# A change to a kernel

A Trainium2 kernel in Tile. Each change is traced through the code before it is run; then its result is given, and at the end why.

## The inputs

From the reference program:

~~~python
D_MODEL = 1024
BATCH = 1
SEQ = 256
DEPTH = 4
GRID_W = 64
CTX_LEN = 256
N_MIXERS = 3
EPS = 1e-6
NEG_INF = -1e30
ROPE_BASE = 10000.0
ADA_STD = 0.02
A_HEADS = 16
A_KV_HEADS = 4
A_HEAD_DIM = 64
A_WINDOW = 128
A_BLOCK = 128
A_WIDTH = A_HEADS * A_HEAD_DIM
A_KV_WIDTH = A_KV_HEADS * A_HEAD_DIM
A_IN = 2 * A_WIDTH + 2 * A_KV_WIDTH
B_HEADS = 8
B_NOPE = 128
B_ROPE = 64
B_VDIM = 128
B_Q_RANK = 256
B_KV_RANK = 128
B_BLOCK = 128
B_WIDTH = B_HEADS * B_VDIM
B_IN = B_Q_RANK + B_KV_RANK + B_ROPE + B_WIDTH
C_HEADS = 4
C_QK_DIM = 128
C_V_DIM = 256
C_QK_WIDTH = C_HEADS * C_QK_DIM
C_WIDTH = C_HEADS * C_V_DIM
C_CONV = 5
C_CHUNK = 128
C_IN = 2 * C_QK_WIDTH + 3 * C_WIDTH + 4 * C_HEADS
F_BIAS = 3.0
DEPTH_2 = 1
ATTN_HEADS = 8
ATTN_HD = 64
ATTN_WIDTH = ATTN_HEADS * ATTN_HD
DILATED_PATTERNS = ((128, 1), (512, 4), (2048, 16))
ATTN_BLOCK = 128
DN_HEADS = 4
DN_KD = 128
DN_VD = 128
DN_QK_WIDTH = DN_HEADS * DN_KD
DN_V_WIDTH = DN_HEADS * DN_VD
CONV_K = 4
DN_CHUNK = 64
def setup_inputs(seed=0):
    out = dict(first_inputs(seed))
    for name, value in second_inputs(seed + 1).items():
        if name != "x":
            out[name + "_2"] = value
    return out
def setup_inputs(seed=0):
    import zlib
    import numpy as np
    out = dict(_drawn_inputs(seed))
    spreads = {}
    factors = {'l0_sink': 8.0,
     'l1_g_qa': 3.266,
     'l3_sink': 8.0,
     'norm1_w_2': 4.444,
     'dt_bias_2': 4.01,
     'dn_norm_w_2': 7.798,
     'b_router_2': 64.0,
     'b1_2': 64.0,
     'b2_2': 64.0,
     'norm2_w_2': 8.0}
    for name, (base, spread) in spreads.items():
        noise = np.random.default_rng([zlib.crc32(name.encode()), seed]).standard_normal(out[name].shape)
        drawn = base * np.exp(spread * noise) if base else spread * noise
        out[name] = jnp.asarray(drawn.astype(out[name].dtype))
    for name, factor in factors.items():
        out[name] = (out[name] * factor).astype(out[name].dtype)
    return out
~~~

## The kernel

This version passes the check below. Parts that the changes do not touch are left out, as marked.

~~~python
from contextlib import ExitStack
import numpy as np
import concourse.bass as bass
import concourse.tile as tile
from concourse import mybir
from concourse._compat import with_exitstack
F32 = mybir.dt.float32
F32R = mybir.dt.float32r
BF16 = mybir.dt.bfloat16
I32 = mybir.dt.int32
AF = mybir.ActivationFunctionType
ALU = mybir.AluOpType
AX = mybir.AxisListType
PSUM = bass.MemoryType.PSUM
# ... lines 15 to 36 left out
def tile_model(ctx: ExitStack, tc: tile.TileContext, A, out):
    nc = tc.nc
    V, S, G, T = nc.vector, nc.scalar, nc.gpsimd, nc.tensor
    const = ctx.enter_context(tc.tile_pool(name="const", bufs=1))
    dram = ctx.enter_context(tc.tile_pool(name="dram", bufs=1, space=bass.MemoryType.DRAM))
    ph1 = ctx.enter_context(ExitStack())
    def right(name, bufs):
        return ph1.enter_context(tc.tile_pool(name=name, bufs=bufs, side="right"))
# ... lines 45 to 52 left out
    ps = psst.enter_context(tc.tile_pool(name="ps", bufs=2, space=PSUM))
# ... lines 54 to 59 left out
    ident = cb[:, 0:128]
# ... lines 61 to 68 left out
    slots = const.tile([128, 64], F32, name="slots")
# ... lines 70 to 84 left out
        V.tensor_tensor(lo, src, hi, op=ALU.subtract)
# ... lines 86 to 99 left out
    def psum(tag, shape=(512,), rows=128, bufs=None):
        if len(shape) == 1:
            return ps.tile([rows, shape[0]], F32, name=tag, tag=tag, bufs=bufs)
        return ps.tile([rows, *shape], F32, name=tag, tag=tag, bufs=bufs)
    def mm(o, l, r, start=True, stop=True):
        return T.matmul(o, l, r, start=start, stop=stop)
    def evac(o, i):
        cnt[0] += 1
        if cnt[0] % 2:
            S.activation(o, i, AF.Copy)
        else:
            V.tensor_copy(o, i)
# ... lines 112 to 125 left out
        V.tensor_tensor(dst, th2, src, op=ALU.mult)
# ... lines 127 to 144 left out
    def quarters(p, ls, chs, start, stop):
        def prod(g):
            return mm(p[32 * g:32 * g + 32, :], ls[g // 2], chs[g // 2][:, g % 2, :], start, stop)
        first = prod(2)
        with tc.issue_after(first.ins), tc.high_priority():
# ... lines 150 to 177 left out
        V.tensor_tensor(m, p, brow, op=ALU.add)
# ... lines 179 to 183 left out
    def mod_cols(m, gpre, nj, pool=None):
        p = psum("ada", (4, 128), bufs=1)
        for q in range(4):
            T.transpose(p[:, q, :], m[:, q * 128:(q + 1) * 128], ident)
# ... lines 188 to 201 left out
    def gate_bcast(m, nj, pool, tag, bufs=None, ptag="t"):
        gs = []
        parts = halves(m)
        for j in range(nj):
            g = pool.tile([128, 1024], F32, name="gateb", tag=tag, bufs=bufs)
            for b in range(2):
                p = psum(ptag)
                spread(p, 128 + 2 * b + j, parts)
                evac(g[:, b * 512:(b + 1) * 512], p)
# ... lines 211 to 230 left out
        for hh in range(2):
# ... lines 232 to 238 left out
    def make_hT(a, b, t, hT):
# ... lines 240 to 242 left out
        for hh in range(2):
            p = psum("t", (4, 128))
            f = tmp.tile([128, 4, 128], F32, name="hf", tag="th")
            for q in range(4):
                k = hh * 4 + q
                T.transpose(p[:, q, :], xn[:, k * 128:(k + 1) * 128], ident)
# ... lines 249 to 265 left out
    def gate_proj(src, n, hT, nt):
# ... lines 267 to 270 left out
        for t in range(0, nt, 2):
# ... lines 272 to 276 left out
            evac(gr, pr)
            for q in range(2):
                T.transpose(p[:, t + q, :], gr[:, q * 128:(q + 1) * 128], ident[0:n, 0:n])
# ... lines 280 to 338 left out
        V.tensor_tensor(b, b, ropeS, op=ALU.mult)
# ... lines 340 to 343 left out
    def first_layer(lp, w_v, w_k):
# ... lines 345 to 347 left out
        def tokens(t):
            nc.sync.dma_start(x[t], A["xin"][t])
            xn = normalised(t, hT)
            for hh in range(2):
                p = psum("t", (4, 128))
                for q in range(4):
                    k = hh * 4 + q
                    T.transpose(p[:, q, :], xn[:, k * 128:(k + 1) * 128], ident)
                for q in range(2):
                    evac(xT[2 * hh + q][:, :, t * 128:(t + 1) * 128], p[:, 2 * q:2 * q + 2])
        def modulation(hh):
# ... lines 359 to 368 left out
            for q in range(4):
                T.transpose(p[:, q, :], m[:, q * 128:(q + 1) * 128], ident)
# ... lines 371 to 390 left out
        for hh in range(2):
# ... lines 392 to 405 left out
    def layer_a(i, need_ctx, hT):
        NQ = 512 if need_ctx else 256
        nj = 2 if need_ctx else 1
        with ExitStack() as st:
# ... lines 410 to 422 left out
            if i == 0:
                hT, pk, pv = first_layer(lp, w_v, w_k)
                nc.sync.dma_start(cr, A["crope"])
                for m in range(2):
                    evac(kTs[m], pk[m])
                for t in range(4):
                    evac(v[:, t, :], pv[t])
            else:
                wv, wk = w_v(), w_k()
            for a in range(2 if i else 0):
                for t in range(2 * a, 2 * a + 2):
                    p = psum("mm", (256,))
                    proj_t(p, t, wv, hT)
                    evac(v[:, t, :], p)
                sl = slice(256 * a, 256 * a + 256)
                for m in range(2):
                    p = psum("mm", (256,))
                    proj_f(p, wk[m], hT, sl)
                    evac(kTs[m][:, sl], p)
# ... lines 442 to 452 left out
            if i == 0:
                nc.sync.dma_start(slots, A["slots"])
            for t in range(8):
# ... lines 456 to 458 left out
                evac(qT, p)
# ... lines 460 to 470 left out
                for hf in range(2):
# ... lines 472 to 506 left out
                    for qt in range(2):
# ... lines 508 to 510 left out
                        for kb in range(4):
                            T.transpose(tp[:, kb, :], e[:, kb * 128:(kb + 1) * 128], ident)
                        evac(pT[:, :, qt * 128:(qt + 1) * 128], tp)
                    if need_ctx:
                        e = es_[ei + 2]
                        tp = psum("t", (4, 128))
                        for qt in range(2):
                            V.tensor_scalar(e[:, qt * 256:(qt + 1) * 256], e[:, qt * 256:(qt + 1) * 256],
                                            den[:, 4 * hf + 2 + qt:4 * hf + 3 + qt], None, ALU.mult)
                            for kb in range(2):
                                T.transpose(tp[:, 2 * kb + qt, :], e[:, qt * 256 + kb * 128:qt * 256 + (kb + 1) * 128], ident)
                        evac(pTc.rearrange("p a b -> p (a b)"), tp.rearrange("p a b -> p (a b)"))
# ... lines 523 to 558 left out
    def layer_b(i, hT):
        scale = 192.0 ** -0.5
        with ExitStack() as st:
# ... lines 562 to 577 left out
            def compress(part, t, w1):
# ... lines 579 to 594 left out
                for q in range(2):
                    T.transpose(tp[:, q, :], an[:, q * 128:(q + 1) * 128], ident)
# ... lines 597 to 620 left out
            for h in range(8):
                if h % 2 == 0:
                    uq = wsplit(A["l1_w_uq"][h // 2], (2, 384))
                    qs = []
                    for j in (2, 0, 1):
# ... lines 626 to 632 left out
                        evac(q, p)
# ... lines 634 to 640 left out
                    for j in range(2):
# ... lines 642 to 648 left out
                        evac(v, p)
# ... lines 650 to 656 left out
                for qt in range(2):
# ... lines 658 to 671 left out
                    for kb in range(4):
                        T.transpose(tp[:, kb, :], e[:, kb * 128:(kb + 1) * 128], ident)
                    evac(pT[:, :, sl], tp)
# ... lines 675 to 690 left out
                for qt in range(2):
                    V.tensor_scalar(e[:, qt * 256:(qt + 1) * 256], e[:, qt * 256:(qt + 1) * 256], rd2[:, qt:qt + 1], None, ALU.mult)
                    for kb in range(2):
                        T.transpose(tp[:, 2 * kb + qt, :], e[:, qt * 256 + kb * 128:qt * 256 + (kb + 1) * 128], ident)
                evac(pTc.rearrange("p a b -> p (a b)"), tp.rearrange("p a b -> p (a b)"))
# ... lines 696 to 711 left out
    def layer_c(i, hT):
        with ExitStack() as st:
# ... lines 714 to 724 left out
            def values(h):
# ... lines 726 to 728 left out
                for t in range(4):
                    p = psum("mm", (256,))
                    proj_t(p, t, wv, hT)
                    evac(va[:, t, 0:256], p)
# ... lines 733 to 760 left out
            for d in range(2):
                for t in range(4):
                    mm(pc[32 * d:32 * d + 32, t * 128:(t + 1) * 128], lf[:, d, t, :], tri[d])
                    mm(pu[32 * d:32 * d + 32, t * 128:(t + 1) * 128], ug[:, d, t, :], ident)
# ... lines 765 to 799 left out
            for q in range(4):
                tp = psum("t", (4, 64))
                for t in range(4):
                    T.transpose(tp[:, t, :], qr[q][:, t, :], ident[0:64, 0:64])
                evac(qc[:, q], tp)
# ... lines 805 to 808 left out
            V.tensor_tensor(adx, ident[0:64, 0:64].unsqueeze(2).to_broadcast([64, 64, 4]),
# ... lines 810 to 814 left out
            evac(alb.rearrange("p a b -> p (a b)"), p)
            for h in range(4):
# ... lines 817 to 840 left out
                for t in range(4):
                    T.transpose(tp[:, t, :], kT[:, t * 128:(t + 1) * 128], ident)
                evac(kt, tp)
# ... lines 844 to 847 left out
                evac(ST, ss)
                hs = lp.tile([128, 4, 256], F32, name="hs", tag="hs", bufs=1)
                for d in range(2):
# ... lines 851 to 861 left out
                    for j, t in enumerate(CHUNK_ORDER[d]):
# ... lines 863 to 869 left out
                        if j < 3:
# ... lines 871 to 877 left out
                            else:
                                evac(Cn, p3)
# ... lines 880 to 905 left out
                for j in range(2):
                    tp = psum("t", (4, 128))
                    for t in range(4):
                        T.transpose(tp[:, t, :], hs[:, t, j * 128:(j + 1) * 128], ident)
# ... lines 910 to 925 left out
    def mixer(hT):
        ring0 = ring_pool(0)
        with ExitStack() as st:
# ... lines 929 to 984 left out
            for h in range(4):
                for j in range(3):
# ... lines 987 to 998 left out
                    for t in range(2):
                        T.transpose(tp[:, t, :], th[:, 256 + t * 128:256 + (t + 1) * 128], ident)
                    evac(tok[j][:, :, h, :], tp)
                    pump(PM)
            for src, act in ((A["w_dz_2"], True), (A["w_av_2"], False)):
                for hh in range(2):
                    w = [wsplit(src[hh, c], (4, 256)) for c in range(2)]
                    for t in range(2):
# ... lines 1007 to 1011 left out
                        else:
                            evac(vat[:, t, hh], p)
# ... lines 1014 to 1037 left out
            for t in range(2):
# ... lines 1039 to 1049 left out
                for j, src in enumerate((k, kb, q, qd)):
                    tp = psum("t", (4, 128))
                    for h in range(4):
                        T.transpose(tp[:, h, :], src[:, h, :], ident)
# ... lines 1054 to 1056 left out
                    evac(f, tp)
# ... lines 1058 to 1065 left out
            idb = ident.unsqueeze(1).to_broadcast([128, 4, 128])
            for l in range(6):
                for t in range(2):
                    am = tmp.tile([128, 4, 128], F32, name="am", tag="th")
                    G.tensor_tensor(am, AT[:, t], lev[:, l].unsqueeze(1).to_broadcast([128, 4, 128]), op=ALU.mult)
                    if l == 0:
                        V.tensor_tensor(DT[:, t], idb, am, op=ALU.subtract)
                        p = psum("s", (4, 128))
                        for h in range(4):
                            T.transpose(p[:, h, :], DT[:, t, h, :], ident)
                        evac(Dm[:, t], p)
# ... lines 1077 to 1093 left out
            for t in range(2):
# ... lines 1095 to 1097 left out
                evac(u[:, t], p)
# ... lines 1099 to 1101 left out
                evac(wT[:, t], p)
            Sst = lp.tile([128, 4, 128], F32, name="Sst", tag="fT")
            vn = lp.tile([128, 2, 4, 128], F32, name="vn", tag="dec")
            for t in range(2):
                po = psum("o", (4, 128), bufs=1)
                for cc in range(2):
                    rs = slice(64 * cc, 64 * cc + 64)
                    first = t == 0 and cc == 0
                    if first:
# ... lines 1111 to 1116 left out
                    for h in range(4):
                        if not first:
                            mm(po[rs, h, :], qdT[:, t, h, rs], Sst[:, h, :], True, False)
                        mm(po[rs, h, :], inT[rs, t, h, rs], vn[rs, t, h, :], first, True)
# ... lines 1121 to 1125 left out
                    if first:
# ... lines 1127 to 1141 left out
                for h in range(4):
                    T.transpose(tp[:, h, :], zz[:, h, :], ident)
                V.tensor_scalar(mixT[1][:, :, t * 128:(t + 1) * 128], tp, smc("dnw"), None, ALU.mult)
            for pr in range(4):
                qk = []
                for j in range(2):
                    p = projT(A["w_aqk_2"][4 * j + pr])
                    y = lp.tile([128, 256], F32, name="aqk", tag=f"aqk{j}", bufs=1)
                    evac(y, p)
# ... lines 1151 to 1153 left out
                for hf in range(2):
                    h0 = 64 * hf
                    pT = lp.tile([128, 2, 256], F32, name="apT", tag="apT", bufs=2)
                    for t in range(2):
# ... lines 1158 to 1170 left out
                        for kb in range(t + 1):
                            T.transpose(tp[:, kb, :], e[:, kb * 128:(kb + 1) * 128], ident)
                        evac(pT[:, 0:t + 1, t * 128:(t + 1) * 128], tp[:, 0:t + 1, :])
# ... lines 1174 to 1180 left out
                evac(mixT[0][:, pr, :], o)
# ... lines 1182 to 1233 left out
    def ring_pool(i):
        return ctx.enter_context(tc.tile_pool(name=f"ring{i}", bufs=RING[i], reuse_waits="tile"))
# ... lines 1236 to 1241 left out
    def wload(at=[0]):
        e, c = order[at[0]]
        t = rings[at[0] % (SPLIT + sum(RING) + 4)].tile([128, 2048], F32, name="w", tag="w")
        at[0] += 1
# ... lines 1246 to 1270 left out
    def prepare():
# ... lines 1272 to 1274 left out
        for p in range(3):
            rs = slice(32 * p, 32 * p + 32)
            S.activation(sel[rs], ident[rs, rs], AF.Copy)
# ... lines 1278 to 1289 left out
    def gate_halves():
# ... lines 1291 to 1294 left out
        evac(g2, p)
    b1fs = []
    def begin_route():
# ... lines 1298 to 1302 left out
        for nm in ("pos", "gate"):
# ... lines 1304 to 1309 left out
        for q in range(4):
            rs = slice(32 * q, 32 * q + 32)
            S.activation(rt["id4"][rs], ident[rs, rs], AF.Copy)
# ... lines 1313 to 1317 left out
        V.tensor_tensor(w, w, a.to_broadcast([128, 8, 32]), op=ALU.mult)
# ... lines 1319 to 1326 left out
    def modulate(dst, src, ks):
        a, b = mods[5][0:2]
        for i, k in enumerate(ks):
            if k % 2:
                S.activation(dst[:, i, :], src[:, i, :], AF.Identity, scale=a[:, k], bias=b[:, k])
            else:
                V.tensor_scalar(dst[:, i, :], src[:, i, :], a[:, k], b[:, k], ALU.mult, ALU.add)
    def logits(t, k0, n, part, lg):
        tp = psum("t", (4, 128))[:, 0:n]
        for q in range(n):
            T.transpose(tp[:, q, :], x[t][:, (k0 + q) * 128:(k0 + q + 1) * 128], ident)
        f = tmp.tile([128, 4, 128], F32, name="xT", tag="rows", bufs=2)[:, 0:n]
        last = k0 + n == 8
        for q in range(0, n, 2):
            evac(f[:, q:q + 2], tp[:, q:q + 2])
        ahead = 8 if t == 0 else 6
        for q in range(n):
# ... lines 1344 to 1348 left out
            if k == ahead - 1:
                s = tmp.tile([128, 512], F32, name="rows", tag="rows", bufs=2)[:, 0:128]
                evac(s, part)
                mm(lg, s, rt["id4"], True, t == 0)
    def choose(t, p, r):
# ... lines 1354 to 1360 left out
        V.tensor_scalar(eq, l, top[:, 3:4], None, ALU.is_equal)
        V.reduce_sum(left, gr, axis=AX.X)
# ... lines 1363 to 1365 left out
        V.tensor_tensor(sel, gr, eq, op=ALU.add)
        rt["top"][t] = top
    def gates(t):
# ... lines 1369 to 1373 left out
        V.tensor_tensor(gr, gr, sel, op=ALU.mult)
        V.reduce_sum(left, gr, axis=AX.X)
        V.reciprocal(left, left)
        V.tensor_scalar(rt["gate"][:, t], gr, left, None, ALU.mult)
# ... lines 1378 to 1399 left out
    def places(t):
        pos, sel = rt["pos"], rt["sel"]
        tri, one = rt["cM"][:, 0:128], rt["cM"][:, 128:256]
# ... lines 1403 to 1406 left out
        V.scalar_tensor_tensor(pos[:, t], p, 1.0, sel[:, t], ALU.add, ALU.mult)
        V.tensor_scalar(pos[:, t], pos[:, t], -1.0, None, ALU.add)
        if t == 0:
            rt["P"] = new_P()
        for j in range(2):
            V.tensor_scalar(rt["P"][:, t, slices(j)], slots, pos[:, t, j:j + 1], None, ALU.is_equal)
# ... lines 1413 to 1417 left out
    def route():
        one, sel = rt["cM"][:, 128:256], rt["sel"]
        rt["pe"] = ctx.enter_context(tc.tile_pool(name="pe", bufs=1, space=PSUM, reuse_waits="tile"))
# ... lines 1421 to 1434 left out
        for i in range(4):
            modulate(x0[:, 2 * i:2 * i + 2], rt["px"][i], (2 * i, 2 * i + 1))
        gates(1)
        return rt["pos"], rt["gate"], num
    def experts(pos, gate, num):
        h = xc
        with ExitStack() as st:
            ep = st.enter_context(tc.tile_pool(name="ep", bufs=1, side="right", reuse_waits="tile"))
# ... lines 1443 to 1445 left out
            def add_b2():
                g2f = ep.tile([128, 1024], F32, name="g2f", tag="yeh")
                tmps = ep.tile([128, 1024], F32, name="tmps", tag="yel")
                for b in range(2):
                    p = gtile()
                    mm(p, ident[:, 64 * b:64 * b + 1].to_broadcast([128, 128]), g2)
                    evac(g2f[:, b * 512:(b + 1) * 512], p)
                g4, gT = [tmps[:, 512 * i:512 * i + 512].rearrange("p (a b) -> p a b", b=128) for i in range(2)]
                V.memset(g4, 0.0)
                for t in range(2):
                    tp = gtile()
                    for c in range(4):
                        V.tensor_copy(g4[:, c, 32 * c:32 * c + 32], gate[:, t])
                        T.transpose(tp[:, c * 128:(c + 1) * 128], g4[:, c], ident)
                    evac(gT.rearrange("p a b -> p (a b)"), tp)
                    for hh in range(2):
# ... lines 1462 to 1465 left out
                        w = ep.tile([128, 512], F32, name="gm", tag="gm")
                        V.tensor_tensor(w, py, g2f[:, sl], op=ALU.mult)
                        V.tensor_tensor(y[:, t, sl], y[:, t, sl], w, op=ALU.add)
            def onehots(P, e, s0=0):
                for t in range(2):
                    at = pos[:, t, e:e + 1]
                    if s0:
                        ats = ep.tile([128, 1], F32, name="ats", tag="ats")
                        V.tensor_scalar(ats, at, -float(s0), None, ALU.add)
                        at = ats
                    V.tensor_scalar(P[:, t], slots, at, None, ALU.is_equal)
            def gather(P, n, dst, ks, ps=None):
                w, first = n * 64, None
                step = min(512 // w, ks[1] - ks[0])
                for k0 in range(ks[0], ks[1], step):
                    p = (gtile() if ps is None else ps).rearrange("p (a b) -> p a b", b=w)
                    for t in range(2):
                        for k in range(k0, k0 + step):
                            i = mm(p[:, k - k0, :], h[:, t, k * 128:(k + 1) * 128], P[:, t, :], t == 0 and k == k0, t == 1 and k == k0 + step - 1)
                            first = first or i
                    modulate(dst[:, k0:k0 + step, :], p, range(k0, k0 + step))
                return first
            def transposed(P, dst):
                p = gtile()
                for t in range(2):
                    T.transpose(p[:, t * 128:(t + 1) * 128], P[:, t], ident)
                evac(dst, p[:, 0:256])
            def slot_gates(P, e, gs):
                p = gtile()
                for j in range(2):
                    for t in range(2):
                        for hh in range(2):
                            mm(p[64 * hh:64 * hh + 64, j:1 + j], P[:, t, slices(j)], gate[:, t, e + j:e + j + 1], t == 0, t == 1)
                V.tensor_copy(gs, p[:, 0:2])
            conds, umss = {}, [ep.tile([128, 3, 512], F32, name=f"ums{i}", tag=f"ums{i}") for i in range(2)]
            def count(e):
                conds[e] = nc.values_load(num[0:1, e:e + 1], min_val=0, max_val=256)
            def announce(after, label):
                with tc.issue_after(after.ins):
                    tc.mark_branch_hint_location(label, "LikelyTaken", [mybir.EngineType.PE])
            def up_proj(w1, hg, xs, k0=0, k1=8):
                for k in range(k0, k1):
                    for b in range(4):
                        i = mm(block(hg, b)[0], xs[:, k, :], w1[k][:, b * 512:(b + 1) * 512], False, k == 7)
                        if k == k0 and b == 0:
                            first = i
                return first
            def swiglu(gate, up, um, rs=slice(0, 128)):
                gm = ep.tile([128, 512], F32, name="gm", tag="gm")[rs]
                V.tensor_scalar(gm, gate, 7.0, None, ALU.min)
                S.activation(um, gm, AF.Sigmoid, scale=1.702)
                V.tensor_tensor(gm, gm, um, op=ALU.mult)
                V.tensor_scalar(um, up, -7.0, 7.0, ALU.max, ALU.min)
                V.scalar_tensor_tensor(um, um, 1.0, gm, ALU.add, ALU.mult)
            def act_T(um):
                tp = gtile()
                aT = ep.tile([128, 4, 128], F32, name="aT", tag="aT")
                for q in range(4):
                    T.transpose(tp[:, q * 128:(q + 1) * 128], um[:, q * 128:(q + 1) * 128], ident)
                evac(aT.rearrange("p a b -> p (a b)"), tp)
                return aT
            def down_proj(aT, e, gs, take):
                p = ytile()
                for kk in range(8):
                    for hh in range(2):
                        i = T.matmul(p[64 * hh:64 * hh + 64, :], aT[:, kk % 4, 64 * (kk // 4):64 * (kk // 4) + 64],
                                     w2_tile(e, kk, hh), start=kk == 0, stop=kk == 7)
                        if kk == hh == 0:
                            announce(i, f"down{e}")
                for hh in range(2):
                    sl = slice(hh * 512, (hh + 1) * 512)
                    rs = slice(64 * hh, 64 * hh + 64)
                    take(sl, p[rs, :], gs[rs], g2[rs])
                return i
            def scatter(gT, ye):
                for t in range(2):
                    for hh in range(2):
                        sl = slice(hh * 512, (hh + 1) * 512)
                        py = ytile()
                        for i, part in enumerate(ye):
                            mm(py, gT[:, t * 128:(t + 1) * 128], part[:, sl], i == 0, i == len(ye) - 1)
                        V.tensor_tensor(y[:, t, sl], y[:, t, sl], py, op=ALU.add)
            def new_P1():
                return ep.tile([128, 512], F32, name="P1", tag="gm")[:, 0:128].rearrange("p (a b) -> p a b", b=64)
            xs1 = ep.tile([128, 8, 64], F32, name="xs1")
            aT1 = xs1[:, 0:4]
            gT1 = xs1[:, 4:8].rearrange("p a b -> p (a b)")
            def half(g):
                return slice(64 * g, 64 * g + 64)
# ... lines 1555 to 1561 stand in the diff
                return up_proj(w1s[e], hgs[g], xs1[:, :, 32 * g:32 * g + 32], k0, k1)
# ... lines 1563 to 1572 stand in the diff
                        r = 64 * hh + 32 * (kk % 2)
                        i = mm(p[r:r + 32, :], aT1[:, kk % 4, 32 * (kk // 4):32 * (kk // 4) + 32],
# ... lines 1575 to 1591 stand in the diff
                    for hh in range(2):
                        sl = slice(hh * 512, (hh + 1) * 512)
                        py = ps[hh]
                        mm(py, gT1[half(hh), t * 128:(t + 1) * 128], ye1[half(hh)])
                        V.tensor_tensor(y[:, t, sl], y[:, t, sl], py, op=ALU.add)
                return first
            xq, gTs, Pq = {0: rt["x0"]}, {}, {0: rt["P"]}
            def prep(q, part):
                if part == 0:
                    Pq[q] = new_P()
                    for j in range(2):
                        onehots(Pq[q][:, :, slices(j)], 2 * q + j)
                    xq[q] = (ep if q % 2 else rt["pool"]).tile([128, 8, 128], F32, name="xq", tag="xq")
                gather(Pq[q], 2, xq[q], (4 * part, 4 * part + 4))
                if part == 1:
                    prepare_sum(q)
            def prepare_sum(q):
                gs = ep.tile([128, 2], F32, name="gsq", tag="gsq", bufs=2)
                slot_gates(Pq[q], 2 * q, gs)
                gTs[q] = (twice(30, F32R) if q == 15 else new_gT(F32R), gs)
                if q < 15:
                    transposed(Pq[q], gTs[q][0])
            def new_gT(dt):
                return ep.tile([128, 256], dt, name="gTq", tag="gTq", bufs=2)
            def twice(e, dt):
                P = new_P()
                for j in range(2):
                    onehots(P[:, :, slices(j)], e)
                gT = new_gT(dt)
                transposed(P, gT)
                return gT
            yes = {}
            def down(e, aT):
                last = e == 30
                if e % 2 == 0:
                    yes[e // 2] = [ep.tile([128, 1024], F32R, name=f"ye{nm}", tag=f"ye{nm}") for nm in ("h" if last else "hl")]
                ys = yes[e // 2]
                gs = gTs[e // 2][1]
                to = slices(e % 2)
                def take(sl, p, gs, g2):
                    w = ep.tile([128, 512], F32, name="gm", tag="gm")[to]
                    V.scalar_tensor_tensor(w, p, gs, g2, ALU.mult, ALU.mult)
                    two_parts(ys[0][to, sl], ys[0][64:128, sl] if last else ys[1][to, sl], w)
                while len(w2s.get(e, ())) < 4:
                    wload()
                return down_proj(aT, e, gs[:, e % 2:e % 2 + 1], take)
            def banks():
                return [pe.tile([128, 512], F32, name=f"hg{g}", tag=f"hg{g}") for g in range(2)]
            def down_others(e, hg=None):
                n, ums, ps = conds[e], umss[e % 2], banks()
                with tc.If(n > 64, label=f"down{e}"):
                    if hg is not None:
                        mm(hg[:, 0, 0:1], ident, ident[:, 0:1])
                    announce(down_more(e, 1, 0, ums[:, 0], ps), f"down{e}.1")
                    with tc.If(n > 96, label=f"down{e}.1"):
                        announce(down_more(e, 1, 1, ums[:, 0], ps), f"down{e}.2")
                        with tc.If(n > 128, label=f"down{e}.2"):
                            for j in (2, 3):
                                for g in range(2):
                                    down_more(e, j, g, ums[:, j - 1], ps)
# ... lines 1652 to 1658 stand in the diff
                        announce(up_more(e, ps, 1), f"up{e}.2")
# ... lines 1660 to 1666 stand in the diff
            def prepare_end():
                fr = ep.tile([1, 1024], F32, name="fr", tag="yeh")
                nc.sync.dma_start(fr, A["fnorm"])
                g2f = ep.tile([128, 1024], F32, name="g2f", tag="yel")
                fn = rt["pool"].tile([128, 1024], F32, name="fn", tag="xq")
                for hh in range(2):
                    sl = slice(hh * 512, (hh + 1) * 512)
                    p = gtile()
                    mm(p, ident[:, 64 * hh:64 * hh + 1].to_broadcast([128, 128]), g2)
                    evac(g2f[:, sl], p)
                    p = gtile()
                    mm(p, ident[0:1, 0:1].to_broadcast([1, 128]), fr[:, sl])
                    S.activation(fn[:, sl], p, AF.Copy, scale=32.0)
                return g2f, twice(31, F32), fn
            nxt = rt["hg"]
            for e in range(32):
                hg = nxt
                while len(w1s.get(e, ())) < 8:
                    wload()
                if e == 0:
                    count(0)
                up_others(e)
                up_proj(w1s[e], hg, xq[e // 2][:, :, slices(e % 2)])
                if e == 0:
                    prepare_sum(0)
                um = ep.tile([128, 512], F32, name="um", tag="um")
                swiglu(hg[:, 0], hg[:, 1], um)
                nxt = pe.tile([128, 2, 512], F32, name="hg", tag="hg") if e < 31 else None
                if e == 0:
                    aT = act_T(um)
                else:
                    last = down(e - 1, aT)
                    with tc.issue_after(last.ins):
                        aT = act_T(um)
                    down_others(e - 1, nxt)
                if e < 31:
                    count(e + 1)
                    i = bias(e + 1, nxt)
                    announce(i, f"up{e + 1}")
                    with tc.issue_after(i.ins):
                        if e < 30:
                            prep(e // 2 + 1, e % 2)
                        if e and e % 2 == 0:
                            scatter(gTs.pop(e // 2 - 1)[0], yes.pop(e // 2 - 1))
                if e:
                    if e == 20:
                        add_b2()
                    if e == 30:
                        ends = prepare_end()
            g30, gs = gTs.pop(15)
            g2f, gT, fn = ends
            few = ep.tile([128, 8], F32, name="few")
            ms = [few[:, 2 * t:2 * t + 2] for t in range(2)]
            yn = ep.tile([128, 2, 512], F32, name="yn", tag="xq")
            rs = [few[:, 4 + t:5 + t] for t in range(2)]
            def squares(t, hh):
                dump = ep.tile([128, 512], F32, name="fdump", tag="gm")
                S.activation(dump, y[:, t, hh * 512:(hh + 1) * 512], AF.Square, accum_out=ms[t][:, hh:hh + 1])
                if hh == 1:
                    rstd2(rs[t], ms[t])
            def times_fn(t):
                V.tensor_tensor(yn[:, t], y[:, t, 0:512], fn[:, 0:512], op=ALU.mult)
            while len(w2s.get(31, ())) < 4:
                wload()
            def prod(hh, kks, p):
                for kk in kks:
                    i = mm(p[half(kk % 2), :], aT[:, kk % 4, half(kk // 4)], w2_tile(31, kk, hh), kk < 2, kk > 5)
                return i.ins
            def finish(hh, ts):
                sl = slice(hh * 512, (hh + 1) * 512)
                for t in ts:
                    mm(sums[2 * hh + t], gT[:, t * 128:(t + 1) * 128], yl[:, hh], False, True)
                    i = V.tensor_tensor(y[:, t, sl], y[:, t, sl], sums[2 * hh + t], op=ALU.add)
                    if hh == 1:
                        squares(t, 1)
                return i.ins
            ps = [ytile() for _ in range(2)]
            prod(0, range(8), ps[0])
            hg = rt["pe"].tile([128, 2, 512], F32, name="hg", tag="hg")
            sums = [hg[:, 0], hg[:, 1], gtile(), gtile()]
# ... lines 1747 to 1749 left out
            yl = ep.tile([128, 2, 512], F32, name="yl", tag="yeh")
            V.scalar_tensor_tensor(yl[:, 0], ps[0], gs[:, 1:2], g2f[:, 0:512], ALU.mult, ALU.mult)
            i = prod(1, range(4), ps[1])
# ... lines 1753 to 1756 left out
            with tc.issue_after(prod(1, range(4, 8), ps[1])):
                finish(0, (1,))
            down_others(31)
            i = V.scalar_tensor_tensor(yl[:, 1], ps[1], gs[:, 1:2], g2f[:, 512:1024], ALU.mult, ALU.mult)
# ... lines 1761 to 1783 left out
def _consts():
    f = np.float32
    ident = np.eye(128, dtype=f)
# ... lines 1787 to 1790 left out
    ropeC = np.cos(ang)[:, idx].T.astype(f)
    ropeS = np.sin(ang)[:, idx].T.astype(f)
# ... lines 1793 to 1798 left out
    consts = np.concatenate([ident, selg], axis=1)
# ... lines 1800 to 1818 left out
    return {"consts": consts, "crope": crope, "maskA": maskA, "cC": cC, "cH": cH,
            "cM": np.concatenate([1 - ge, np.ones((128, 128), f)], axis=1),
            "slots": np.broadcast_to(np.arange(64).astype(f), (128, 64))}
def _layout(inp):
# ... lines 1823 to 1830 left out
    def cols(v):
        return v.reshape(-1, 128).T
# ... lines 1833 to 1867 left out
    for hh in range(2):
# ... lines 1869 to 1943 left out
~~~

## The check

Each version is built for the chip and then run in the instruction-level simulator with its race detector on. The run must end, and the outputs must be finite and agree with the reference within bounds. A version can fail by a data race, a semaphore race, a deadlock, NaN or inf, wrong values, a read of memory that it has not written, or a refusal by the build. The simulator fills memory that was never written with NaN and refuses most reads of bytes that still belong to an earlier tile. Tile gives a tile its slot at its first write; tiles of one tag take their slots in the order in which the code first writes them, while other ready work may be reordered; a deadlock over slots is found when the kernel is built.

## Change 1, to the kernel above

~~~diff
--- before.py
+++ after.py
@@ -1555,7 +1555,19 @@
             def gather_more(e, j, ps):
                 P1 = new_P1()
                 onehots(P1, e, 64 * j)
-                return gather(P1, 1, xs1, (0, 8), ps)
+                for t in range(2):
+                    for f in range(2):
+                        i = mm(ps[1][half(f), :], P1[:, t], h[:, t, 512 * f:512 * f + 512], t == 0, t == 1)
+                        if t == f == 0:
+                            first = i
+                xr = ep.tile([128, 512], F32, name="xr", tag="gm")
+                evac(xr, ps[1])
+                tp = ps[0].rearrange("p (a b) -> p a b", b=64)
+                for f in range(2):
+                    for q in range(4):
+                        T.transpose(tp[:, 4 * f + q, :], xr[half(f), q * 128:(q + 1) * 128], ident[half(f), half(f)])
+                modulate(xs1, tp, range(8))
+                return first
             def up_more(e, hgs, g, k0=0, k1=8):
                 if k0 == 0:
                     bias(e, hgs[g])
@@ -1563,10 +1575,20 @@
             def act_more(hgs, g, um):
                 swiglu(hgs[g][0:64], hgs[g][64:128], um[half(g)], half(g))
             def down_more(e, j, g, um, ps):
+                P1 = new_P1()
+                for t in range(2):
+                    at = ep.tile([128, 1], F32, name="ats", tag="ats")
+                    V.tensor_scalar(at, pos[:, t, e:e + 1], -float(64 * j + 32 * g), None, ALU.add)
+                    for i in range(2):
+                        V.tensor_scalar(P1[:, t, 32 * i:32 * i + 32], slots[:, 0:32], at, gate[:, t, e:e + 1], ALU.is_equal, ALU.mult)
                 tp = ps[0]
                 for q in range(4):
                     T.transpose(tp[:, q * 64:(q + 1) * 64], um[half(g), q * 128:(q + 1) * 128], ident[half(g), half(g)])
                 evac(aT1.rearrange("p a b -> p (a b)"), tp[:, 0:256])
+                for t in range(2):
+                    for hh in range(2):
+                        mm(tp[half(hh), 256 + t * 128:384 + t * 128], P1[:, t], ident)
+                evac(gT1, tp[:, 256:512])
                 p = ps[1]
                 for kk in range(8):
                     for hh in range(2):
@@ -1575,17 +1597,6 @@
                                w2_tile(e, kk, hh), kk < 2, kk > 5)
                         if kk == hh == 0:
                             first = i
-                P1 = new_P1()
-                for t in range(2):
-                    at = ep.tile([128, 1], F32, name="ats", tag="ats")
-                    V.tensor_scalar(at, pos[:, t, e:e + 1], -float(64 * j + 32 * g), None, ALU.add)
-                    for i in range(2):
-                        V.tensor_scalar(P1[:, t, 32 * i:32 * i + 32], slots[:, 0:32], at, gate[:, t, e:e + 1], ALU.is_equal, ALU.mult)
-                tp = ps[0]
-                for t in range(2):
-                    for hh in range(2):
-                        mm(tp[half(hh), t * 128:(t + 1) * 128], P1[:, t], ident)
-                evac(gT1, tp[:, 0:256])
                 ye1 = ep.tile([128, 512], F32, name="ye1", tag="gm")
                 V.tensor_tensor(ye1, p, g2, op=ALU.mult)
                 for t in range(2):
@@ -1652,7 +1663,7 @@
             def up_others(e):
                 n, ums, ps = conds[e], umss[e % 2], banks()
                 with tc.If(n > 64, label=f"up{e}"):
-                    announce(gather_more(e, 1, ps[1]), f"up{e}.1")
+                    announce(gather_more(e, 1, ps), f"up{e}.1")
                     up_more(e, ps, 0)
                     act_more(ps, 0, ums[:, 0])
                     with tc.If(n > 96, label=f"up{e}.1"):
@@ -1660,7 +1671,7 @@
                         act_more(ps, 1, ums[:, 0])
                         with tc.If(n > 128, label=f"up{e}.2"):
                             for j in (2, 3):
-                                gather_more(e, j, ps[1])
+                                gather_more(e, j, ps)
                                 for g in range(2):
                                     up_more(e, ps, g)
                                     act_more(ps, g, ums[:, j - 1])
~~~

### Trace

1. The diff, hunk by hunk.
- Hunk 1, `gather_more`: the call to `gather` is replaced. Four matmuls go into `ps[1]` halves, a new `xr` (tag `gm`) is evacuated from it, eight transposes go into `ps[0]` viewed as (8, 64), and `modulate(xs1, tp, range(8))` follows.
- Hunk 2, `down_more`: the `P1` build (tags `gm`, `ats`) moves to the top. The `gT1` matmuls move ahead of the down projection and write `ps[0]` columns 256:512.
- Hunk 3: the old `P1`, `tp` and `gT1` block is removed.
- Hunks 4 and 5, `up_others`: `gather_more` now receives the list `ps` (tags `hg0`, `hg1`) instead of `ps[1]`.

2. New gather matmuls: shapes and flags. `P1[:, t]` is [128 tokens, 64 slots] as the stationary operand. `h[:, t, 512*f:512*f+512]` is [128, 512]. The output `ps[1][half(f), :]` is [64, 512] fp32, one bank.
- Trip (t0,f0): start, partitions 0:64. Trip (t0,f1): start, partitions 64:128. Trips (t1,f0) and (t1,f1) accumulate.
- Does the second start clear the first group's bits? The Trainium skill, "PSUM — Partial Sum Buffer", states that a first matmul clears bits over the bank only on the quadrants it writes. Group f0 owns quadrants 0-1 and group f1 owns quadrants 2-3, so both sums survive.
- All four read 128 rows from partition 0, so they share one row tile and differ only in column tile. That sharing is allowed.

3. `xr` and tag `gm`. `evac(xr, ps[1])` writes all 128 × 512 elements before any read. `P1`'s last reader is the (t1,f1) matmul, which the evacuation needs anyway. Even with one slot for `gm`, `P1` is released before `xr` is written, so no slot cycle forms. The next `gm` tile, in `swiglu`, is written after the up projection, which depends on `xs1` and hence on the transposes that read `xr`.

4. Values through the transposes. `xr[64f+s, c]` is the value of slot s at feature 512f+c. The transpose of `xr[half(f), q*128:(q+1)*128]` is [128, 64], and it lands in `tp[:, 4f+q, :]`. Feature 512f+128q+p sits in chunk k = 4f+q, and `modulate` applies `a[:, k]`, `b[:, k]` with i = k. This matches the old `gather` layout. All 8 × 64 = 512 columns are written before `modulate` reads them.

5. Where the transposes read and write. The line is `T.transpose(tp[:, 4 * f + q, :], xr[half(f), ...], ident[half(f), half(f)])` with `tp = ps[0]`.
- f=0, q=0..3: operands on partitions 0:64, output columns 0:256, partitions 0:128.
- f=1, q=0..3: operands on partitions 64:128, output columns 256:512, partitions 0:128.
- The Trainium skill, "TensorE: Matmul & The Clock Gate", states that a transpose is a matmul and that the row of the tile position comes from the operands' start partition. So f=0 runs on row tile 0 and f=1 on row tile 64, both 64 rows high.
- The same page reports that matmuls in distinct row groups run concurrently, starting a few nanoseconds apart. They start and end in program order, but they overlap.
- `ps[0]` is `pe.tile([128, 512], F32)`, 2 KiB per partition, a single bank. Both groups write all four quadrants of it.

6. Does anything separate (f0,q3) from (f1,q0)? They are adjacent on TensorE. Both read `xr`, written by the single `evac`, so the one wait on it sits before (f0,q0). Their output columns, 192:256 and 256:320, are disjoint, so there is no write-after-write dependency on bytes. No instruction of another engine touches `ps[0]` until `modulate`, after all eight. Tile gives two TensorE instructions queue order only, which does not suffice across row tiles. The Trainium skill's PSUM page states that two TensorE writes from different row tiles of one tiling mode into one bank and quadrant collide, and that software must synchronise them. Each write here is 64 fp32 columns wide, above the width at which the error was measured. The suspicion stays open: this is an unordered pair in one PSUM bank.

7. Did the old code have such a pair here? The old `gather` used only 128-row matmuls into `ps[1]`. The `down_more` transposes use one `half(g)` per call into `ps[0]`, and the final products `gT1[half(hh), ...]` go to `ps[hh]`, one bank per row tile. The conflict in step 6 is therefore new.

8. Is the branch run? It sits under `tc.If(n > 64)`. There are 256 tokens, and `top[:, 3:4]` points to four experts each, which gives 1024 assignments over 32 experts, a mean of 32. The routing need not be even, so some counts above 64 are likely. The router lines are left out, so the counts cannot be formed.

9. `ps[0]` reuse in `up_more`. `bias(e, hgs[0])` writes the bank that `modulate` reads. That is a cross-engine write-after-read on one tile, which Tile orders with a semaphore. For j = 2, 3 the new writes to `ps[0]` and `ps[1]` follow the reads by `act_more` under the same tracking. The body of `bias` is left out. `modulate` alternates VectorE and ScalarE on one bank, and Tile serialises those same-bank pairs.

10. `down_more`, moved block.
- `P1` reads `pos` and `gate`, written in routing, and `slots`, loaded earlier, and both 32-column halves are written for each t.
- The `gT1` matmuls write columns 256:384 (t0) and 384:512 (t1), each with start and stop set, on both partition halves. `evac(gT1, tp[:, 256:512])` reads 256 fully written columns.
- A start clears bits and not data, so columns 0:256 are intact.
- The 64-row transposes are now followed on TensorE by 128-row matmuls in the same bank. `evac(aT1..., tp[:, 0:256])` stands between them in program order on that bank, and the bank tracker chains them through it. Their row groups also overlap.
- `aT1` is `xs1[:, 0:4]` and `gT1` is `xs1[:, 4:8]`, which are disjoint, so the earlier `gT1` write leaves the down projection's operand alone.
- `P1` is released after its matmuls, before `ye1` takes `gm`.
- `py = ps[0]` is written after `evac(gT1, ...)`, which it depends on through `gT1`.
- The removed block carried only the waits that the moved copy recreates.

11. Weighing. Values, written bytes, slots and PSUM flags close in steps 2 to 4, 9 and 10. One fault remains: the f=0 and f=1 transposes in `gather_more` write one bank of `ps[0]` from two row tiles with only queue order between them. It occurs on every schedule the first time an expert exceeds 64 tokens, which step 8 makes likely. The forecast is a PSUM bank conflict reported as a data race.

Verdict before the run: it fails with a data race (chance of passing: 12 in 100).

### Result

The version failed with a data race.

~~~text
PsumBankConflict: PSUM bank conflict (core 0): PE WRITE(hg0_15403) and the earlier PE WRITE(hg0_15403) both use PSUM bank 5, partitions 0-31, and nothing orders them: the earlier instruction is PE instruction #6899 and engine PE is only synchronized with PE instructions through #6895. PSUM collision: two Tensor Engine matmuls from different row tiles (stationary operands at SBUF partitions 0 and 64, tiling mode 64x128) write the same PSUM bank quadrant (partitions 0-127 and 0-127) without ordering. The PE array runs different row tiles of one tiling mode concurrently; on trn2 this is NRT error 1004 (PSUM_COLLISION) at 4 or more fp32 columns per matmul and silently wrong sums at 1-2 columns.
Prior Instruction I-15422 :  PE Matmult out=[dt.float32@hg0_15403_set+192:[[512, 128], [1, 64]]] in=[dt.float32@cb_84_set:[[132, 64], [1, 64]], dt.float32@xr_15417_set+384:[[512, 64], [1, 128]]] start_tensor_calc=True stop_tensor_calc=True is_transpose=True tile_size=(64, 128) tile_position=(0, 0) 
Current Instruction I-15423 :  PE Matmult out=[dt.float32@hg0_15403_set+256:[[512, 128], [1, 64]]] in=[dt.float32@cb_84_set+8512:[[132, 64], [1, 64]], dt.float32@xr_15417_set+32768:[[512, 64], [1, 128]]] start_tensor_calc=True stop_tensor_calc=True is_transpose=True tile_size=(64, 128) tile_position=(64, 0) 
~~~

## Trying a fix

Steps 5 and 6 found it. I-15422 is (f=0, q=3), position (0, 0), columns 192:256 of `hg0`; I-15423 is (f=1, q=0), position (64, 0), columns 256:320. Each row tile needs its own bank, and `ps[1]` is free once `evac(xr, ps[1])` has read it.

~~~diff
--- before.py
+++ after.py
@@ -1563,9 +1563,9 @@
                 xr = ep.tile([128, 512], F32, name="xr", tag="gm")
                 evac(xr, ps[1])
-                tp = ps[0].rearrange("p (a b) -> p a b", b=64)
                 for f in range(2):
+                    tp = ps[f].rearrange("p (a b) -> p a b", b=64)
                     for q in range(4):
-                        T.transpose(tp[:, 4 * f + q, :], xr[half(f), q * 128:(q + 1) * 128], ident[half(f), half(f)])
-                modulate(xs1, tp, range(8))
+                        T.transpose(tp[:, q, :], xr[half(f), q * 128:(q + 1) * 128], ident[half(f), half(f)])
+                    modulate(xs1[:, 4 * f:4 * f + 4], tp, range(4 * f, 4 * f + 4))
                 return first
             def up_more(e, hgs, g, k0=0, k1=8):
~~~

The f=0 transposes fill columns 0:256 of `ps[0]`, the f=1 ones columns 0:256 of `ps[1]`, so no bank sees two row tiles unordered. The evacuation into `xr` orders the reuse of `ps[1]`, and each `modulate` keeps chunk k = 4f+q while reading only written columns. No tile is added. The remaining risk is a fault hidden behind the first, in `down_more` or in the left-out `bias`; the shared bank in `down_more` has an evacuation between its writers. Chance of passing: 85 in 100.

The patched version passed the check.

The run confirms that one bank per row tile clears the message and that the values stay within bounds; the patched version was not run on a chip. The patch cures the fault and adds no wait between the two groups of transposes. It gives up only the single `modulate` call and a `ps[1]` that was free during it. The forecast's remaining risk in `down_more` did not show. No printed line calls for another mend.

## Why change 1 failed

The rule is in the message and on the Trainium skill's PSUM page, cited in step 6: TensorE writes from different row tiles of one tiling mode into one bank and quadrant collide unless software synchronises them. Disjoint columns do not help.

Before the change, `gather` used 128-row matmuls alone, so all its writes came from one row tile.

A chip would be harmed too: the page reports error 1004 at 4 or more fp32 columns, and these writes have 64 (not run on a chip).

The trace in hindsight. Steps 5 and 6 decided it: step 6 named the very pair that was reported, with the right rule.

Step 8 rested on left-out router lines and a guess about the routing. The result settles that this conflict inside `tc.If(n > 64)` is reported. Step 9 rested on the left-out body of `bias`. The patched version's pass, with `down_more` as change 1 left it, settles steps 9 and 10 for the simulator only, and only on the branches that ran.

To carry over. When a change adds matmuls or transposes whose operands start at different partitions (0 and 64), check the PSUM bank and quadrants that each row tile writes. Where two row tiles of one tiling mode write the same bank and quadrant, disjoint columns do not keep them apart; give each its own PSUM tile or put a real wait in between.
